# A change to a kernel

A Trainium2 kernel in raw Bass. Each change is traced through the code before it is run; then its result is given, and at the end why.

## The inputs

From the reference program:

~~~python
D_MODEL = 2048
BATCH = 1
SEQ = 256
DEPTH = 2
DEC_BATCH = 1
DEC_SEQ = 64
PAST_LEN = 512
CHUNK = 64
QBLOCK = 128
HEAD_DIM = 64
MIX_WIDTH = D_MODEL
GROUP_WIDTH = MIX_WIDTH // 4
A_HEADS = GROUP_WIDTH // HEAD_DIM
A_KV_HEADS = 2
A_WINDOW = 128
A_WIN_CHUNKS = A_WINDOW // CHUNK
B_HEADS = 4
B_QK_DIM = 64
B_V_DIM = GROUP_WIDTH // B_HEADS
C_HEADS = 8
C_Q_RANK = 384
C_KV_RANK = 128
C_NOPE = 64
C_ROPE = 32
C_V_DIM = GROUP_WIDTH // C_HEADS
ROPE_THETA = 10000.0
D_HEADS = 8
D_HEAD_DIM = GROUP_WIDTH // D_HEADS
D_FF = 4 * D_MODEL
PLE_DIM = 256
NORM_EPS = 1e-6
NEG = -1e30
IN_SPLITS = (A_HEADS * HEAD_DIM, A_KV_HEADS * HEAD_DIM, A_KV_HEADS * HEAD_DIM,
             B_HEADS * 2 * B_QK_DIM, B_HEADS * 2 * B_QK_DIM, B_HEADS * B_V_DIM,
             C_Q_RANK, C_KV_RANK, C_ROPE,
             D_HEADS * D_HEAD_DIM, D_HEADS * D_HEAD_DIM, D_HEADS * D_HEAD_DIM, D_HEADS)
IN_WIDTH = sum(IN_SPLITS)
kernel_name = 'hybrid_stream_encoder_step'
~~~

The reference program's inputs, by name, type and shape:

~~~text
x_prompt: float32 [1, 256, 2048]
x_sample: float32 [1, 64, 2048]
p_prompt: float32 [2, 1, 256, 256]
p_sample: float32 [2, 1, 64, 256]
cache_a_k: float32 [2, 1, 128, 2, 64]
cache_a_v: float32 [2, 1, 128, 2, 64]
cache_b_k: float32 [2, 1, 512, 4, 2, 64]
cache_b_v: float32 [2, 1, 512, 4, 128]
cache_c_kv: float32 [2, 1, 512, 128]
cache_c_krope: float32 [2, 1, 512, 32]
cache_d_k: float32 [2, 1, 512, 8, 64]
cache_d_v: float32 [2, 1, 512, 8, 64]
cache_d_logf: float32 [2, 1, 512, 8]
g_mix: float32 [2, 2048]
w_in: float32 [2, 2048, 4392]
a_gq: float32 [2, 64]
a_gk: float32 [2, 64]
a_sinks: float32 [2, 8]
b_gq: float32 [2, 64]
b_gk: float32 [2, 64]
b_lq1: float32 [2, 64]
b_lk1: float32 [2, 64]
b_lq2: float32 [2, 64]
b_lk2: float32 [2, 64]
b_gout: float32 [2, 128]
c_gcq: float32 [2, 384]
c_wq_up: float32 [2, 384, 768]
c_gckv: float32 [2, 128]
c_wkv_up: float32 [2, 128, 1024]
c_gqn: float32 [2, 64]
c_gkn: float32 [2, 64]
c_gqr: float32 [2, 32]
c_gkr: float32 [2, 32]
d_gq: float32 [2, 64]
d_gk: float32 [2, 64]
d_bf: float32 [2, 8]
w_out: float32 [2, 2048, 2048]
g_mlp: float32 [2, 2048]
w_up: float32 [2, 2048, 8192]
w_down: float32 [2, 8192, 2048]
g_ple: float32 [2, 2048]
w_ple: float32 [2, 256, 2048]
w_ple_gate: float32 [2, 2048, 2048]
~~~

## The kernel

This version passes the check below. Parts that the changes do not touch are left out, as marked.

~~~python
import concourse.bass as bass
from concourse import mybir
from contextlib import ExitStack
DM, SEQ, DSEQ, PAST, DEPTH = 2048, 256, 64, 512, 2
TOK = SEQ + DSEQ
CHUNK, WINDOW = 64, 128
HD = 64
ROPE, CQR, CKVR = 32, 384, 128
FF, PLE = 8192, 256
EPS = 1e-6
NEG = -1e30
KB = DM // 128
UK = 2
RING = 4
FG = FF // DM
W_A, W_B, W_CL, W_CR, W_D, W_F = 0, 768, 2304, 2816, 2848, 4384
CEXT, DEXT = HD + ROPE, HD + 2
KEYS = PAST + DSEQ
ALLK = KEYS + SEQ
# ... lines 20 to 30 left out
MAPS = 4
def items_of(group):
    return [((0, 1), 0, 128), ((2, 3), 128, 128)] if group == "B" else [((m,), m * HD, HD) for m in range(MAPS)]
ITEMS = [(j, maps, col, w) for j, g in enumerate(GROUPS) for maps, col, w in items_of(g)]
N_ITEMS = len(ITEMS)
N_MAPS = MAPS * len(GROUPS)
def build(nc, I, O):
    f32 = mybir.dt.float32
    ALU, ACT, AX = mybir.AluOpType, mybir.ActivationFunctionType, mybir.AxisListType
# ... lines 40 to 52 stand in the diff
        gains = sb("gains", [128, 3, KB])
        ones = sb("ones", [128, 128])
        eps = sb("eps", [128, 1])
# ... lines 56 to 71 stand in the diff
        fcum = sb("fcum", [128, 7, 8])
        fsm = sb("fsm", [128, 8, 24])
        mx = sb("mx", [128, N_MAPS, 3])
        sums = sb("sums", [128, N_MAPS, 3])
        sm = sb("sm", [128, N_MAPS, 3])
# ... lines 77 to 92 stand in the diff
        ident = table[:, T_ID:T_ID + 128]
        tri = table[:, T_TRI:T_TRI + 128]
# ... lines 95 to 98 left out
            return vec[:, VOFF[name]:VOFF[name] + w]
        raw_loaded = [sem(f"raw_loaded{i}") for i in range(RING)]
# ... lines 101 to 109 stand in the diff
        inv_ready = sem("inv_ready")
        sig_in = sem("sig_in")
        sig_ready = sem("sig_ready")
# ... lines 113 to 140 left out
        hid_copied = sem("hid_copied")
# ... lines 142 to 147 left out
        pleT_copied = sem("pleT_copied")
# ... lines 149 to 151 left out
        x_loaded = sem("x_loaded")
        x_full = sem("x_full")
        x_copied = sem("x_copied")
        y_full = sem("y_full")
        y_copied = sem("y_copied")
        cleared = sem("cleared")
        pe_passed = sem("pe_passed")
        pool_passed = sem("pool_passed")
# ... lines 160 to 165 stand in the diff
        SLOPE_A = [2.0 ** -(h + 1) for h in range(8)]
        SLOPE_B = [2.0 ** -(2 * (h + 1)) for h in range(4)]
# ... lines 168 to 183 left out
        PREP_BASE, _t = {}, [0, 0]
# ... lines 185 to 226 left out
        def values(j, col, w, t):
            g, hh = GROUPS[j], j % 2
            if g == "C":
                return vtok[:, t, col:col + w]
            if t < 4:
                return vtok[:, t, 0:HD] if g == "A" else vtok[:, t, col:col + w]
            tile = {4: 2, 5: 0, 6: 1}[t]
            if g == "A":
                return proj[:, tile, 640 + hh * HD:640 + (hh + 1) * HD]
# ... lines 236 to 252 stand in the diff
            sp.dma_start(arena[0:DSEQ, 0:DM], I["x_sample"][0, :, :]).then_inc(x_loaded, 16)
            with sp.Fori(0, DEPTH) as l:
                w_in = I["w_in"]
                chunk(l, 0, w_in, 0, W_A, 512, 2)
                chunk(l, 2, w_in, 0, W_A + 512, 256, 4)
                for c in range(3):
                    chunk(l, 3 + 2 * c, w_in, 0, W_B + 512 * c, 512, 2)
                chunk(l, 9, w_in, 0, W_CL, 512, 2)
                load(l, 11, 0, 16 * 32, w_in[l, :, W_CR:W_D].rearrange("(a p) n -> p a n", p=128))
                load(l, 11, 1, 16 * 8, w_in[l, :, W_F:W_F + 8].rearrange("(a p) n -> p a n", p=128))
                for hh in range(2):
                    for half in range(2):
                        c0 = hh * 384 + half * 192
                        load(l, 11, 2 + 3 * hh + half, 576,
                             I["c_wq_up"][l, :, c0:c0 + 192].rearrange("(a p) n -> p a n", p=128))
# ... lines 268 to 284 stand in the diff
                             hid[:, :, :].rearrange("p a b -> p (a b)")[:, tile * DM:(tile + 1) * DM]).then_inc(x_loaded, 16)
            sp.wait_ge(y_copied, 12)
            sp.dma_start(O["y_sample"][0, :, :], arena[0:DSEQ, 0:DM]).then_inc(x_loaded, 16)
            sp.wait_ge(x_loaded, 96)
# ... lines 289 to 291 left out
        def _(pool):
            def hold(s, value):
                pool.wait_ge(s, value)
# ... lines 295 to 307 stand in the diff
                with nc.allow_non_contiguous_dma("feature-major gains"):
                    for i, name in enumerate(("g_mix", "g_mlp", "g_ple")):
                        pool.dma_start(gains[:, i, :], I[name][l, :].rearrange("(a p) -> p a", p=128)).then_inc(vec_loaded, 16)
                pool.dma_start(flog[:, 0:4, :], I["cache_d_logf"][l, 0, :, :].rearrange("(t p) h -> p t h", p=128))\
                    .then_inc(fc_loaded, 16)
                def loads(j):
# ... lines 314 to 316 left out
                    if g == "A":
                        pool.dma_start(kcache[:, 3, 0:HD], I["cache_a_k"][l, 0, :, hh, :]).then_inc(kc_loaded, 16)
                    elif g in "BD":
                        src = (I["cache_b_k"][l, 0].rearrange("(t p) h c d -> p t (h c d)", p=128) if g == "B"
                               else I["cache_d_k"][l, 0].rearrange("(t p) h d -> p t (h d)", p=128))
                        pool.dma_start(kcache[:, :, :], src[:, :, hh * 256:(hh + 1) * 256]).then_inc(kc_loaded, 16)
                    elif hh == 0:
                        pool.dma_start(kcache[:, :, 0:CKVR], I["cache_c_kv"][l, 0].rearrange("(t p) d -> p t d", p=128))\
                            .then_inc(kc_loaded, 16)
                        pool.dma_start(kcache[:, :, CKVR:CKVR + ROPE],
                                       I["cache_c_krope"][l, 0].rearrange("(t p) d -> p t d", p=128)).then_inc(kc_loaded, 16)
                    hold(job_out, l * 8 + j + 1)
                    if g == "A":
                        pool.dma_start(vtok[:, 3, 0:HD], I["cache_a_v"][l, 0, :, hh, :]).then_inc(vc_loaded, 16)
                    elif g in "BD":
                        src = (I["cache_b_v"][l, 0].rearrange("(t p) h d -> p t (h d)", p=128) if g == "B"
                               else I["cache_d_v"][l, 0].rearrange("(t p) h d -> p t (h d)", p=128))
                        pool.dma_start(vtok[:, 0:4, :], src[:, :, hh * 256:(hh + 1) * 256]).then_inc(vc_loaded, 16)
                def store(dst, src):
                    pool.dma_start(dst, src).then_inc(stored, 16)
# ... lines 337 to 341 left out
                def stored_group(n):
                    pool.wait_ge(stored, 16 * (l * N_STORED + STORED[n]))
                    pool.sem_inc(proj_free, 1)
# ... lines 345 to 372 left out
                loads(7)
                stored_group(3)
# ... lines 375 to 380 stand in the diff
        VC = [1, 2, 3, 4, 4, 4, 5, 6]
        @block.tensor
        def _(pe):
            mm = nc.tensor.matmul
            def hold(s, value):
                pe.wait_ge(s, value)
                pe.sem_inc(pe_passed, 1)
# ... lines 388 to 410 stand in the diff
            def w_in_chunk(l, c, no, first=False):
                n0, units, nk, ncol, _ = c
                half = no % 2
# ... lines 414 to 420 stand in the diff
                            wv = w[:, 0:16 * n].rearrange("p (a n) -> p a n", a=16)
                            for k in range(nk):
                                last = mm(ps[:, 4 * half + t, 32 * u:32 * u + n], xg[:, k * TOK + t * 128:k * TOK + t * 128 + 128],
                                          wv[:, k, :], start=(k == 0), stop=(k == nk - 1))
                        else:
                            wv = w[:, 0:nk * ncol].rearrange("p (a n) -> p a n", a=nk)
                            for k in range(nk):
                                kk = u * nk + k
# ... lines 429 to 432 left out
                    last.then_inc(unit_used, 1)
            def tr(out, in_):
                return nc.tensor.transpose(out, in_, ident[0:in_.shape[0], 0:in_.shape[0]])
            def prep(l, j):
                g = GROUPS[j] if j != "lat" else None
                for i, (what, m) in enumerate(PREP[j]):
# ... lines 439 to 442 left out
                    if what in ("q", "cq", "kn", "ckvn"):
                        src = {"q": lambda t: query_src(j, m, t), "kn": lambda t: new_key_src(j, m, t),
# ... lines 445 to 448 left out
                        tr(ps[0:w, b, o:o + 128], src(0)[:, :])
                        tr(ps[0:w, b, o + 128:o + 256], src(1)[:, :])
                        s = 0 if o else 256
                        tr(ps[0:w, b, s:s + DSEQ], src(2)[0:DSEQ, :]).then_inc(prep_full, 1)
                    else:
                        for t in range(3 if g == "A" else 0, 4):
                            src = kcache[:, t, 0:CKVR] if what == "ckvc" else cached_key_src(j, m, t)
                            last = tr(ps[0:src.shape[1], b, t * 128:(t + 1) * 128], src)
                        last.then_inc(prep_full, 1)
            def latents(l, j):
                hh = j - 4
                n = PREP_BASE["lat"]
                a, d = prep_waits(l, "lat", len(PREP["lat"]))
                hold(prep_copied[0], a)
                hold(prep_copied[1], d)
                if hh:
                    hold(hid_copied, l * 16 + 2 * j)
                w = [unit(l, 11, 2 + 3 * hh + i)[:, 0:576].rearrange("p (a n) -> p a n", a=3) for i in range(2)]
                for t in range(3):
                    for i in range(2):
                        for k in range(3):
                            last = mm(ps[:, t, i * 192:(i + 1) * 192], cqT[:, k * TOK + t * 128:k * TOK + t * 128 + 128],
# ... lines 471 to 473 left out
                    else:
                        last.then_inc(unit_used, 2)
# ... lines 476 to 485 left out
                last.then_inc(unit_used, 1)
# ... lines 487 to 564 left out
            for k in range(KB):
# ... lines 566 to 569 left out
                tr(ps[:, k % 8, 256:TOK], arena[0:DSEQ, k * 128:(k + 1) * 128]).then_inc(x_full, 1)
            pe.sem_inc(unit_used, RING)
            with pe.Fori(0, DEPTH) as l:
                hold(half_free, l * CHUNKS + 2)
                for g in "ABCD":
# ... lines 575 to 591 left out
                    if g == "D":
# ... lines 593 to 595 left out
                        for tiles in ([0, 1, 2, 3, 4], [5, 6]):
                            for n, t in enumerate(tiles):
                                rows = DSEQ if t == 4 else 128
# ... lines 599 to 602 left out
                    for j in [jj for jj, gg in enumerate(GROUPS) if gg == g]:
                        if g == "C":
                            latents(l, j)
                        if j % 2 or g in "CD":
                            if g != "C":
                                hold(hid_copied, l * 16 + 2 * j)
# ... lines 609 to 613 left out
                        prep(l, j)
                        attention(l, j)
# ... lines 616 to 632 stand in the diff
                for fb in range(2):
                    for t, o, n in ((0, 0, 128), (1, 128, 128), (2, 256, DSEQ)):
                        last = tr(ps[:, 4 + fb, o:o + n], otmp[0:n, t, fb * 128:(fb + 1) * 128])
                last.then_inc(pleT_full, 1)
# ... lines 637 to 651 stand in the diff
                        rms_feature(l, 2, 1)
            hold(half_free, DEPTH * CHUNKS + 2)
# ... lines 654 to 672 left out
        def sq_views(name):
            out, at = [], 0
# ... lines 675 to 678 left out
        def prep_target(j, what, m, b):
# ... lines 680 to 686 left out
            if what == "q":
                return qT[0:K, m, :], ps[0:K, b, 0:TOK]
            if what == "kn":
                return kT[0:K, m, PAST:ALLK], ps[0:K, b, 0:TOK]
            k0 = PAST - cached_keys(GROUPS[j])
            return kT[0:K, m, k0:PAST], ps[0:K, b, k0:PAST]
        def scale_of(g):
            return CEXT ** -0.5 if g == "C" else HD ** -0.5
# ... lines 695 to 704 stand in the diff
            def norm(l, name):
                n = l * N_NORM + NORM[name] + 1
                for (src, t, h, w, _), dst in zip(norm_views(name), sq_views(name)):
                    last = A(dst, src, ACT.Square)
# ... lines 709 to 711 left out
                for _, t, h, w, o in norm_views(name):
                    lo, hi = spans.get(w, (o, o))
# ... lines 714 to 717 left out
            def prep(l, j):
                for i in range(0, len(PREP[j]), 2):
                    what, m = PREP[j][i]
                    act.wait_ge(prep_full, l * N_PREP + prep_no(j, i) + 1)
                    dst, src = prep_target(j, what, m, i % 8)
                    A(dst, src, ACT.Copy).then_inc(prep_copied[0], 1)
# ... lines 724 to 739 left out
            def attention(l, j):
# ... lines 741 to 743 left out
                for it in its:
# ... lines 745 to 749 left out
                    A(probT[:, 384:384 + nb * 64], ps[:, 5, 0:nb * 64], ACT.Copy)
                    A(probT[0:DSEQ, 384 + nb * 64:448 + nb * 64], ps[0:DSEQ, 5, nb * 64:nb * 64 + 64], ACT.Copy)\
# ... lines 752 to 755 left out
                for fb in range(2):
# ... lines 757 to 766 stand in the diff
                for j, g in enumerate(GROUPS):
# ... lines 768 to 772 left out
                    if j == 4:
# ... lines 774 to 776 left out
                        A(fsm[:, 2, :], fsm[:, 1, :], ACT.Exp, scale=-1.0).then_inc(fz_act, 1)
# ... lines 778 to 780 left out
                    if g == "C":
                        hh = j - 4
                        for i in range(0, 7, 2):
                            if i < 6:
                                act.wait_ge(lat_full, l * 16 + 8 * hh + 2 + i + 1)
                            else:
                                act.wait_ge(unit_used, l * UNITS + LAT0 + 3 * hh + 3 + RING)
                            b = 3 + i if i < 5 else i - 5
                            src = ps[:, b, :].rearrange("p (m d) -> p m d", m=MAPS)
                            A(kext[:, i, :, 0:HD], src[:, :, 0:HD], ACT.Copy)
                            A(vtok[:, i, :].rearrange("p (m d) -> p m d", m=MAPS), src[:, :, HD:128], ACT.Copy)\
# ... lines 792 to 795 left out
                    if j == 6:
                        act.wait_ge(proj_copied, l * N_WIN + 10)
# ... lines 798 to 819 stand in the diff
            STEPS = 1024
            count = [0]
# ... lines 822 to 828 stand in the diff
            def add(out, a, b):
                return V.tensor_tensor(out, a, b, ALU.add)
            def squares_pass(l, chunks):
# ... lines 832 to 837 stand in the diff
                    if i == 0:
                        dve.wait_ge(proj_free, l * 4 + "ABCD".index(g) + 1)
                    for t in range(3):
                        if t < 2:
                            dve.wait_ge(proj_full, l * 2 * N_WIN + 2 * no + t + 1)
                        else:
                            dve.wait_ge(unit_used, l * UNITS + n0 + units + RING)
# ... lines 845 to 874 left out
            def prep(l, j):
                for i in range(1, len(PREP[j]), 2):
                    what, m = PREP[j][i]
                    dve.wait_ge(prep_full, l * N_PREP + prep_no(j, i) + 1)
                    dst, src = prep_target(j, what, m, i % 8)
                    V.tensor_copy(dst, src).then_inc(prep_copied[1], 1)
            def bias_and_max(l, it):
                j, maps, _, _ = ITEMS[it]
                g, hh = GROUPS[j], j % 2
                for m in maps:
# ... lines 885 to 903 left out
                    if g == "A":
                        sink = v("a_sinks")[:, q:q + 1].broadcast_to([128, 3])
                        done(V.tensor_tensor(mx[:, q, :], mx[:, q, :], sink, ALU.max))
                        V.tensor_tensor(es[:, q, :], sink, mx[:, q, :], ALU.subtract).then_inc(sink_ready, 1)
                    V.tensor_scalar(sm[:, q, :], mx[:, q, :], -scale_of(g), None, ALU.mult).then_inc(shift_ready, 1)
            def attention(l, j):
# ... lines 910 to 912 left out
                for it in its:
# ... lines 914 to 917 left out
                    dve.wait_ge(probs_ready, l * N_MAPS + j * MAPS + maps[-1] + 1)
# ... lines 919 to 935 left out
                    V.tensor_copy(probT[:, 0:384], ps[:, 4, 0:384]).then_inc(probT_copied[1], 1)
# ... lines 937 to 954 left out
            def block_done(l, n0, no, m, units=8):
                if m < 3:
                    dve.wait_ge(bank_full, l * 3 * CHUNKS + 3 * no + m + 1)
                else:
                    dve.wait_ge(unit_used, l * UNITS + n0 + units + RING)
            def add_chunk(l, n0, no, half, blk):
# ... lines 961 to 965 left out
                last.then_inc(half_free, 1)
            V.memset(ps[:, :, :], 0.0).then_inc(x_copied, 1)
            dve.sem_inc(job_out, 1)
            dve.wait_ge(cleared, 1)
            for k in range(KB):
                dve.wait_ge(x_full, k + 1)
                last = V.tensor_copy(x[:, k, :], ps[:, k % 8, 0:TOK])
                if k < KB - 1:
                    last.then_inc(x_copied, 1)
# ... lines 975 to 981 stand in the diff
                dve.wait_ge(vec_loaded, 16 * N_VEC * (l + 1))
                V.tensor_scalar(v("a_sinks"), v("a_sinks"), HD ** 0.5, None, ALU.mult)
                V.tensor_scalar(v("b_gout"), v("b_gout"), vec[:, VOFF["lam_init"] + 1:VOFF["lam_init"] + 2], None, ALU.mult)
                mul(otmp[:, 0, 0:HD], v("b_lq1"), v("b_lk1"))
                done(mul(otmp[:, 0, HD:2 * HD], v("b_lq2"), v("b_lk2")))
# ... lines 987 to 991 left out
                for j, g in enumerate(GROUPS):
# ... lines 993 to 1000 left out
                    if j == 4:
# ... lines 1002 to 1017 left out
                        V.tensor_scalar(d, u, 1.0, 1e-30, ALU.subtract, ALU.add).then_inc(fz_ready, 1)
# ... lines 1019 to 1030 left out
                    if g == "C":
                        hh = j - 4
                        for t in range(3):
                            if t < 2:
                                dve.wait_ge(lat_full, l * 16 + 8 * hh + t + 1)
                            else:
                                dve.wait_ge(unit_used, l * UNITS + LAT0 + 3 * hh + 2 + RING)
                            V.tensor_copy(qext[:, t, :, :], ps[:, t, 0:MAPS * CEXT].rearrange("p (m d) -> p m d", m=MAPS))\
                                .then_inc(lat_copied[1], 1)
                        for i in (1, 3, 5):
                            dve.wait_ge(lat_full, l * 16 + 8 * hh + 2 + i + 1)
                            b = 3 + i if i < 5 else i - 5
                            src = ps[:, b, :].rearrange("p (m d) -> p m d", m=MAPS)
# ... lines 1044 to 1070 left out
                    if g == "D":
# ... lines 1072 to 1078 left out
                        nk = proj[:, :, 512 + hh * 256:768 + hh * 256].rearrange("p t (m d) -> p t m d", m=MAPS)
# ... lines 1080 to 1083 left out
                        V.tensor_scalar(K[:, :, :, HD], fcum[:, :, sel], -(HD ** 0.5), None, ALU.mult)
                        V.memset(K[:, :, :, HD + 1], 1.0)
                        V.memset(Q[:, :, :, HD], 1.0)
                        V.tensor_scalar(Q[:, 0:2, :, HD + 1], fcum[:, 5:7, sel], HD ** 0.5, None, ALU.mult)
                        V.tensor_scalar(Q[:, 2:3, :, HD + 1], fcum[:, 4:5, sel], HD ** 0.5, None, ALU.mult)\
                            .then_inc(ext_ready, 1)
# ... lines 1090 to 1121 stand in the diff
                def finish(b):
                    dve.wait_ge(sig_ready, l * 16 + b + 1)
                    done(mul(plout[:, b, :], t1[:, b % 2, :], plout[:, b, :]))
                    last = add(x[:, b, :], x[:, b, :], plout[:, b, :])
                    if b % 4 == 3:
# ... lines 1127 to 1135 stand in the diff
                dve.wait_ge(half_free, (l + 1) * CHUNKS + 2)
            hflat = hid[:, :, :].rearrange("p a b -> p (a b)")
            for i in range(12):
# ... lines 1139 to 1141 left out
                dst = hflat[:, t * DM + q * 512:t * DM + (q + 1) * 512] if t < 2 else arena[0:DSEQ, q * 512:(q + 1) * 512]
# ... lines 1143 to 1152 left out
def constants():
# ... lines 1154 to 1167 left out
    half = ROPE // 2
    inv = np.float32(10000.0) ** (-np.arange(half, dtype=np.float32) / np.float32(half))
    for tile, first in enumerate((0, 128, PAST)):
# ... lines 1171 to 1175 left out
def kernel(**inputs):
# ... lines 1177 to 1180 left out
    arrays, I, O = {}, {}, {}
    for name, a in {**inputs, **constants()}.items():
        a = np.ascontiguousarray(a)
        arrays[f"in_{name}"] = a
        I[name] = nc.dram_tensor(f"in_{name}", a.shape, mybir.dt.from_np(a.dtype), kind="ExternalInput").ap()
    for name, shape in OUTS:
        O[name] = nc.dram_tensor(f"out_{name}", shape, mybir.dt.float32, kind="ExternalOutput").ap()
# ... lines 1188 to 1190 left out
~~~

## The check

Each version is built for the chip and then run in the instruction-level simulator with its race detector on. The run must end, and the outputs must be finite and agree with the reference within bounds. A version can fail by a data race, a semaphore race, a deadlock, NaN or inf, wrong values, a read of memory that it has not written, or a refusal by the build. The simulator fills memory that was never written with NaN and refuses most reads of bytes that still belong to an earlier tile.

## Change 1, to the kernel above

~~~diff
--- before.py
+++ after.py
@@ -40,13 +40,25 @@
     X = AX.X
     ctx = ExitStack()
     with ctx:
-        def sb(name, shape):
-            return ctx.enter_context(nc.sbuf_tensor(name, shape, f32))
+        f32r = mybir.dt.float32r
+        top = [nc.sbuf_base + (-nc.sbuf_base) % 64]
+        def sb(name, shape, dtype=f32, at=None):
+            words = 1
+            for n in shape[1:]:
+                words *= n
+            if at is None:
+                at = top[0]
+                top[0] += 4 * (words + (-words) % 8)
+            return nc.alloc_sbuf_tensor_at(name, shape, dtype, offset=at)
         def sem(name):
             return ctx.enter_context(nc.semaphore(name))
         x = sb("x", [128, KB, TOK])
+        at = top[0]
         xg = sb("xg", [128, KB * TOK + 64])
+        xhi = sb("xhi", [128, KB, TOK], f32r, at)
+        at = top[0]
         hid = sb("hid", [128, KB, TOK])
+        hhi = sb("hhi", [128, KB, TOK], f32r, at)
         ring = sb("ring", [128, RING, 1024])
         table = sb("table", [128, T_END])
         vec = sb("vec", [128, VW])
@@ -56,16 +68,6 @@
         arena = sb("arena", [128, KB * TOK])
         proj = arena[:, 0:3 * 1544].rearrange("p (t n) -> p t n", t=3)
         plout = arena[:, :].rearrange("p (b n) -> p b n", b=KB)
-        cqT = sb("cqT", [128, 3 * TOK + 64])
-        ckvT = sb("ckvT", [128, ALLK])
-        kT = sb("kT", [128, MAPS, ALLK])
-        qT = sb("qT", [128, MAPS, TOK])
-        kext = sb("kext", [128, 7, MAPS, CEXT])
-        qext = sb("qext", [128, 3, MAPS, CEXT])
-        vtok = sb("vtok", [128, 7, 256])
-        kcache = sb("kcache", [128, 4, 256])
-        prob = sb("prob", [128, 4, 960])
-        probT = sb("probT", [128, 704])
         otok = sb("otok", [128, 3, 256])
         otmp = sb("otmp", [128, 3, 256])
         flog = sb("flog", [128, 7, 8])
@@ -77,16 +79,37 @@
         es = sb("es", [128, 8, 3])
         rinv = sb("rinv", [128, N_MAPS, 3])
         ssq = sb("ssq", [128, 64])
+        root = sb("root", [128, 64])
         rstd = sb("rstd", [128, 64])
         lam = sb("lam", [128, 8])
         rtok = sb("rtok", [128, 3])
         rroot = sb("rroot", [128, TOK])
-        root = sb("root", [128, 64])
         rfeat = sb("rfeat", [128, TOK])
         acc = sb("acc", [128, TOK + 64])
         t0 = sb("t0", [128, 2, TOK])
         t1 = sb("t1", [128, 2, TOK])
-        pleT = sb("pleT", [128, 2, TOK])
+        pleh = sb("pleh", [128, 2, TOK], f32r)
+        plel = sb("plel", [128, 2, TOK], f32r)
+        region = top[0]
+        cqT = sb("cqT", [128, 3 * TOK + 64])
+        ckvT = sb("ckvT", [128, ALLK])
+        kT = sb("kT", [128, MAPS, ALLK])
+        qT = sb("qT", [128, MAPS, TOK])
+        kext = sb("kext", [128, 7, MAPS, CEXT])
+        qext = sb("qext", [128, 3, MAPS, CEXT])
+        vtok = sb("vtok", [128, 7, 256])
+        kcache = sb("kcache", [128, 4, 256])
+        prob = sb("prob", [128, 4, 960])
+        probT = sb("probT", [128, 704])
+        end, top[0] = top[0], region
+        cqT_pad = cqT[:, 3 * TOK:]
+        whi = sb("whi", [128, RING, 1024], f32r)
+        wlo = sb("wlo", [128, RING, 1024], f32r)
+        at = top[0]
+        xlo = sb("xlo", [128, KB, TOK], f32r)
+        htmp = sb("htmp", [128, 2, 4, TOK], f32r, at)
+        hlo = sb("hlo", [128, KB, TOK], f32r)
+        assert max(end, top[0]) <= nc.sbuf_usable_end
         sq = prob[:, :, :].rearrange("p a b -> p (a b)")
         ps = ctx.enter_context(nc.psum_tensor("ps", [128, 8, 512], f32))
         psf = ps[:, :, :].rearrange("p b n -> p (b n)")
@@ -101,9 +124,11 @@
         unit_used = sem("unit_used")
         bank_full = sem("bank_full")
         half_free = sem("half_free")
-        relu_ready = sem("relu_ready")
         hid_ready = sem("hid_ready")
         gained = sem("gained")
+        split_ready = sem("split_ready")
+        hi_ready = sem("hi_ready")
+        lo_ready = sem("lo_ready")
         acc_ready = sem("acc_ready")
         rms_summed = sem("rms_summed")
         rms_ready = sem("rms_ready")
@@ -160,6 +185,7 @@
         step = sem("dve_step")
         block = ctx.enter_context(nc.Block())
         UNITS, TAIL0 = 400, 76
+        TAIL = UNITS - TAIL0
         SLOT = UNITS // RING
         CHUNKS = 44
         N_RMS = 2 + FG
@@ -236,17 +262,21 @@
             return proj[:, tile, 1024 + hh * 256 + col:1024 + hh * 256 + col + w]
         @block.sync
         def _(sp):
-            def load(l, q4, u, dst_cols, src):
+            def load(l, q4, u, dst_cols, src, tail=False):
                 s = u % RING
-                sp.wait_ge(unit_used, l * UNITS + 4 * q4 + u + 1)
+                if tail:
+                    sp.wait_ge(lo_ready, l * TAIL + 4 * q4 + u + 1 - TAIL0 - RING)
+                else:
+                    sp.wait_ge(unit_used, l * UNITS + 4 * q4 + u + 1)
                 dst = ring[:, s, 0:dst_cols]
                 if len(src.shape) == 3:
                     dst = dst.rearrange("p (a n) -> p a n", a=src.shape[1])
                 sp.dma_start(dst, src).then_inc(raw_loaded[s], 16)
-            def chunk(l, q4, w, rows, cols, ncol, kb):
+            def chunk(l, q4, w, rows, cols, ncol, kb, tail=False):
                 for u in range(KB // kb):
                     src = w[l, bass.ds(rows + u * kb * 128, kb * 128), bass.ds(cols, ncol)]
-                    load(l, q4, u, kb * ncol, src.rearrange("(a p) n -> p a n", p=128))
+                    load(l, q4, u, kb * ncol, src.rearrange("(a p) n -> p a n", p=128),
+                         tail and u >= RING if tail == "first" else tail)
             for tile in range(2):
                 sp.dma_start(hid[:, :, :].rearrange("p a b -> p (a b)")[:, tile * DM:(tile + 1) * DM],
                              I["x_prompt"][0, tile * 128:(tile + 1) * 128, :]).then_inc(x_loaded, 16)
@@ -268,17 +298,19 @@
                     load(l, 11, 4 + 3 * hh, 512, I["c_wkv_up"][l, :, hh * 512:(hh + 1) * 512])
                 for c in range(3):
                     chunk(l, 13 + 2 * c, w_in, 0, W_D + 512 * c, 512, 2)
-                with sp.Fori(0, 4) as c:
-                    chunk(l, 19 + 2 * c, I["w_out"], 0, 512 * c, 512, 2)
+                chunk(l, 19, I["w_out"], 0, 0, 512, 2, "first")
+                with sp.Fori(1, 4) as c:
+                    chunk(l, 19 + 2 * c, I["w_out"], 0, 512 * c, 512, 2, True)
                 with sp.Fori(0, FG) as g:
                     with sp.Fori(0, 4) as c:
-                        chunk(l, 27 + 16 * g + 2 * c, I["w_up"], 0, DM * g + 512 * c, 512, 2)
+                        chunk(l, 27 + 16 * g + 2 * c, I["w_up"], 0, DM * g + 512 * c, 512, 2, True)
                     with sp.Fori(0, 4) as c:
-                        chunk(l, 35 + 16 * g + 2 * c, I["w_down"], DM * g, 512 * c, 512, 2)
+                        chunk(l, 35 + 16 * g + 2 * c, I["w_down"], DM * g, 512 * c, 512, 2, True)
                 for c in range(4):
-                    load(l, 91, c, 1024, I["w_ple"][l, :, 512 * c:512 * (c + 1)].rearrange("(a p) n -> p a n", p=128))
+                    load(l, 91, c, 1024, I["w_ple"][l, :, 512 * c:512 * (c + 1)].rearrange("(a p) n -> p a n", p=128),
+                         True)
                 with sp.Fori(0, 4) as c:
-                    chunk(l, 92 + 2 * c, I["w_ple_gate"], 0, 512 * c, 512, 2)
+                    chunk(l, 92 + 2 * c, I["w_ple_gate"], 0, 512 * c, 512, 2, True)
             for tile in range(2):
                 sp.wait_ge(y_copied, 4 * (tile + 1))
                 sp.dma_start(O["y_prompt"][0, tile * 128:(tile + 1) * 128, :],
@@ -295,13 +327,13 @@
                 pool.sem_inc(pool_passed, 1)
             pool.dma_start(table[:, :], I["table"]).then_inc(table_loaded, 16)
             pool.sem_inc(proj_free, 1)
-            for t, val in ((ones[:, :], 1.0), (eps[:, :], EPS), (xg[:, KB * TOK:], 0.0), (cqT[:, 3 * TOK:], 0.0),
+            for t, val in ((ones[:, :], 1.0), (eps[:, :], EPS), (xg[:, KB * TOK:], 0.0), (cqT_pad, 0.0),
                            (acc[:, TOK:], 0.0), (mx[:, :, :], 0.0), (flog[:, :, :], 0.0)):
                 nc.gpsimd.memset(t, val)
             nc.gpsimd.memset(sums[:, :, :], 1.0).then_inc(cleared, 1)
             with pool.Fori(0, DEPTH) as l:
                 hold(job_out, l * 8 + 1)
-                hold(gained, l * 48 + 1)
+                hold(half_free, l * CHUNKS + 2)
                 for name, w in VECS:
                     src = I[name][l, :] if name != "lam_init" else I["lam_init"][l, :]
                     pool.dma_start(vec[:, VOFF[name]:VOFF[name] + w], src.partition_broadcast(128)).then_inc(vec_loaded, 16)
@@ -375,6 +407,11 @@
                 hold(job_out, l * 8 + 9)
                 pool.dma_start(otmp[:, 0:2, :], I["p_prompt"][l, 0].rearrange("(t p) n -> p t n", p=128)).then_inc(ple_loaded, 16)
                 pool.dma_start(otmp[0:DSEQ, 2, :], I["p_sample"][l, 0]).then_inc(ple_loaded, 16)
+                with pool.Fori(0, TAIL // RING) as u4:
+                    for s in range(RING):
+                        hold(hi_ready, l * TAIL + RING * u4 + s + 1)
+                        nc.gpsimd.tensor_tensor(wlo[:, s, :], ring[:, s, :], whi[:, s, :].bitcast(f32), ALU.subtract)\
+                            .then_inc(lo_ready, 1)
             hold(stored, 16 * N_STORED * DEPTH)
         N_VEC = len(VECS) + 3
         KC = [1, 2, 3, 4, 6, 6, 7, 8]
@@ -388,23 +425,34 @@
             def unit(l, q4, u):
                 hold(raw_loaded[u % RING], 16 * (l * SLOT + q4 + u // RING + 1))
                 return ring[:, u % RING, :]
-            def gemm_chunk(l, q4, half, chunk_no, units, nk, src, before_unit=None, before_last=None):
+            def tail_unit(l, q4, u):
+                hold(lo_ready, l * TAIL + 4 * q4 + u + 1 - TAIL0)
+                return [w[:, u % RING, :].rearrange("p (a n) -> p a n", a=UK) for w in (whi, wlo)]
+            def product(out, w, k, m, x2, start, stop):
+                (hi, lo), (xh, xl), cols = w, x2, slice(m * 128, (m + 1) * 128)
+                mm(out, lo[:, k, cols], xh, start=start, stop=False)
+                mm(out, hi[:, k, cols], xl, start=False, stop=False)
+                return mm(out, hi[:, k, cols], xh, start=False, stop=stop)
+            def gemm_chunk(l, q4, half, chunk_no, src, before_unit=None, before_last=None):
+                units, nk = KB // UK, UK
                 hold(half_free, l * CHUNKS + chunk_no + 1)
                 for u in range(units):
-                    w = unit(l, q4, u).rearrange("p (a n) -> p a n", a=nk)
+                    w = tail_unit(l, q4, u)
                     if before_unit:
                         before_unit(u)
                     for m in range(4):
                         if m == 3 and u == 0 and before_last:
                             before_last()
                         for k in range(nk):
-                            last = mm(ps[:, 4 * half + m, 0:TOK], w[:, k, m * 128:(m + 1) * 128], src(u * nk + k),
-                                      start=(u == 0 and k == 0), stop=(u == units - 1 and k == nk - 1))
+                            last = product(ps[:, 4 * half + m, 0:TOK], w, k, m, src(u * nk + k),
+                                           u == 0 and k == 0, u == units - 1 and k == nk - 1)
                         if u == units - 1 and m < 3:
                             last.then_inc(bank_full, 1)
                     last.then_inc(unit_used, 1)
-            def xg_block(k):
-                return xg[:, k * TOK:(k + 1) * TOK]
+            def x_block(k):
+                return xhi[:, k, :], xlo[:, k, :]
+            def hid_block(k):
+                return hhi[:, k, :], hlo[:, k, :]
             def rms_feature(l, p, half):
                 hold(acc_ready, l * 3 + p + 1)
                 mm(ps[:, 4 * half + 3, 0:TOK], ones[:, :], acc[:, 0:TOK], start=True, stop=True).then_inc(rms_summed, 1)
@@ -414,7 +462,7 @@
                 for u in range(units):
                     w = unit(l, n0 // 4, (n0 % 4) + u)
                     if first:
-                        hold(gained, l * 48 + min(KB, (u + 1) * nk + 1) + 1)
+                        hold(gained, l * KB + min(KB, (u + 1) * nk + 1))
                     for t in range(3):
                         if ncol == 40:
                             n = (32, 8)[u]
@@ -616,17 +664,18 @@
                 hold(hid_copied, (l + 1) * 16)
                 with pe.Fori(0, 2) as c2:
                     for h in range(2):
-                        gemm_chunk(l, 19 + 4 * c2 + 2 * h, h, c2 * 2 + h, 8, 2, lambda k: hid[:, k, :])
+                        gemm_chunk(l, 19 + 4 * c2 + 2 * h, h, c2 * 2 + h, hid_block,
+                                   before_unit=lambda u: hold(split_ready, l * 48 + 2 * u + 2))
                 with pe.Fori(0, FG) as g:
                     for c in range(4):
-                        gemm_chunk(l, 27 + 16 * g + 2 * c, c % 2, 4 + 8 * g + c, 8, 2, xg_block,
-                                   before_unit=(lambda u: hold(gained, l * 48 + 16 + 2 * u + 3)) if c == 0 else None,
+                        gemm_chunk(l, 27 + 16 * g + 2 * c, c % 2, 4 + 8 * g + c, x_block,
+                                   before_unit=(lambda u: hold(split_ready, l * 48 + 16 + 2 * u + 2)) if c == 0 else None,
                                    before_last=(lambda: hold(rms_ready, l * N_RMS + g + 2)) if c == 1 else None)
                         if c == 0:
                             hold(half_free, l * CHUNKS + 8 * g + 6)
                             rms_feature(l, 1, 1)
                     for c in range(4):
-                        gemm_chunk(l, 35 + 16 * g + 2 * c, c % 2, 8 + 8 * g + c, 8, 2, lambda k: hid[:, k, :],
+                        gemm_chunk(l, 35 + 16 * g + 2 * c, c % 2, 8 + 8 * g + c, hid_block,
                                    before_unit=(lambda u: hold(hid_ready, l * 64 + g * 16 + 2 * u + 2)) if c == 0 else None)
                 hold(ple_loaded, 32 * (l + 1))
                 hold(half_free, l * CHUNKS + 38)
@@ -637,15 +686,15 @@
                 hold(pleT_copied, l + 1)
                 for c in range(4):
                     hold(half_free, l * CHUNKS + 36 + c + 1)
-                    w = unit(l, 91, c).rearrange("p (a n) -> p a n", a=2)
+                    w = tail_unit(l, 91, c)
                     for m in range(4):
                         for k in range(2):
-                            last = mm(ps[:, 4 * (c % 2) + m, 0:TOK], w[:, k, m * 128:(m + 1) * 128], pleT[:, k, :],
-                                      start=(k == 0), stop=(k == 1))
+                            last = product(ps[:, 4 * (c % 2) + m, 0:TOK], w, k, m, (pleh[:, k, :], plel[:, k, :]),
+                                           k == 0, k == 1)
                         last.then_inc(bank_full if m < 3 else unit_used, 1)
                 for c in range(4):
-                    gemm_chunk(l, 92 + 2 * c, c % 2, 40 + c, 8, 2, xg_block,
-                               before_unit=(lambda u: hold(gained, l * 48 + 32 + 2 * u + 3)) if c == 0 else None,
+                    gemm_chunk(l, 92 + 2 * c, c % 2, 40 + c, x_block,
+                               before_unit=(lambda u: hold(split_ready, l * 48 + 32 + 2 * u + 2)) if c == 0 else None,
                                before_last=(lambda: hold(rms_ready, l * N_RMS + N_RMS)) if c == 1 else None)
                     if c == 0:
                         hold(half_free, l * CHUNKS + 42)
@@ -695,10 +744,19 @@
         @block.scalar
         def _(act):
             A = nc.scalar.activation
-            def gain_pass(l, p, done):
-                act.wait_ge(half_free, done)
+            def gain_pass(l):
+                act.wait_ge(half_free, l * CHUNKS + 2)
                 for b in range(KB):
-                    A(xg[:, b * TOK:(b + 1) * TOK], x[:, b, :], ACT.Copy, scale=gains[:, p, b:b + 1]).then_inc(gained, 1)
+                    A(xg[:, b * TOK:(b + 1) * TOK], x[:, b, :], ACT.Copy, scale=gains[:, 0, b:b + 1]).then_inc(gained, 1)
+            def upper_halves(l, n):
+                for s in range(RING):
+                    act.wait_ge(raw_loaded[s], 16 * (l * SLOT + n + 1))
+                    act.wait_ge(unit_used, l * UNITS + RING * n + s + 1)
+                    A(whi[:, s, :], ring[:, s, :], ACT.Copy).then_inc(hi_ready, 1)
+            def sigmoids(l, c):
+                for b in range(4 * c, 4 * c + 4):
+                    act.wait_ge(sig_in, l * 16 + b + 1)
+                    A(t1[:, b % 2, :], t0[:, b % 2, :], ACT.Sigmoid).then_inc(sig_ready, 1)
             def rms_root(l, n, src, dst):
                 act.wait_ge(rms_summed, l * N_RMS + n + 1)
                 A(dst, src, ACT.Sqrt, bias=eps[:, 0:1], scale=1.0 / DM).then_inc(rms_ready, 1)
@@ -757,10 +815,9 @@
                     act.wait_ge(oT_full, l * 16 + 2 * j + fb + 1)
                     A(hid[:, 2 * j + fb, :], ps[:, 7 - fb, 0:TOK], ACT.Copy).then_inc(hid_copied, 1)
             act.wait_ge(cleared, 1)
-            act.sem_inc(gained, 1)
             with act.Fori(0, DEPTH) as l:
                 act.wait_ge(vec_loaded, 16 * N_VEC * (l + 1))
-                gain_pass(l, 0, l * CHUNKS + 2)
+                gain_pass(l)
                 rms_root(l, 0, ps[:, 3, 0:3], rroot[:, 0:3])
                 act.wait_ge(proj_copied, l * N_WIN + 2)
                 norm(l, "A")
@@ -798,22 +855,22 @@
                         norm(l, "D")
                     prep(l, j)
                     attention(l, j)
-                gain_pass(l, 1, l * CHUNKS + 6)
+                with act.Fori(0, 8) as i:
+                    upper_halves(l, 19 + i)
                 with act.Fori(0, FG) as g:
-                    for c in range(4):
-                        for m in range(4):
-                            if c == 0 and m == 0:
-                                rms_root(l, 1 + g, ps[:, 7, 0:TOK], rroot[:, :])
-                            if m < 3:
-                                act.wait_ge(relu_ready, l * 48 + g * 12 + c * 3 + m + 1)
-                            else:
-                                act.wait_ge(half_free, l * CHUNKS + 2 + 4 + 8 * g + c + 1)
-                            A(hid[:, 4 * c + m, :], t0[:, m % 2, :], ACT.Square).then_inc(hid_ready, 1)
-                gain_pass(l, 2, l * CHUNKS + 38)
-                rms_root(l, 1 + FG, ps[:, 7, 0:TOK], rroot[:, :])
-                for b in range(KB):
-                    act.wait_ge(sig_in, l * 16 + b + 1)
-                    A(t1[:, b % 2, :], t0[:, b % 2, :], ACT.Sigmoid).then_inc(sig_ready, 1)
+                    with act.Fori(0, 3) as i:
+                        upper_halves(l, 27 + 16 * g + i)
+                    rms_root(l, 1 + g, ps[:, 7, 0:TOK], rroot[:, :])
+                    with act.Fori(3, 16) as i:
+                        upper_halves(l, 27 + 16 * g + i)
+                for i in range(9):
+                    upper_halves(l, 91 + i)
+                    if i and i % 2 == 1 and i > 2:
+                        c = (i - 3) // 2
+                        if c == 0:
+                            rms_root(l, 1 + FG, ps[:, 7, 0:TOK], rroot[:, :])
+                        sigmoids(l, c)
+                sigmoids(l, 3)
         @block.vector
         def _(dve):
             V = nc.vector
@@ -822,7 +879,7 @@
             def done(ins):
                 count[0] += 1
                 ins.then_inc(step, 1)
-                dve.wait_ge(step, here[0] * STEPS + count[0])
+                dve.wait_ge(step, here[0] + count[0])
             here = [None]
             def mul(out, a, b):
                 return V.tensor_tensor(out, a, b, ALU.mult)
@@ -832,6 +889,16 @@
                 dve.wait_ge(half_free, l * CHUNKS + 2 + chunks)
                 done(mul(hid[:, :, :], x[:, :, :], x[:, :, :]))
                 V.tensor_reduce(acc[:, 0:TOK], hid[:, :, :].rearrange("p b t -> p t b"), X, ALU.add).then_inc(acc_ready, 1)
+            def gain_split(l, p, chunks):
+                dve.wait_ge(half_free, l * CHUNKS + 2 + chunks)
+                for b in range(0, KB, 2):
+                    for i in range(2):
+                        last = V.tensor_scalar(xhi[:, b + i, :], x[:, b + i, :], gains[:, p, b + i:b + i + 1], None, ALU.mult)
+                    done(last)
+                    for i in range(2):
+                        V.scalar_tensor_tensor(out=xlo[:, b + i, :], in0=x[:, b + i, :], scalar=gains[:, p, b + i:b + i + 1],
+                                               in1=xhi[:, b + i, :].bitcast(f32), op0=ALU.mult, op1=ALU.subtract)\
+                            .then_inc(split_ready, 1)
             def w_in_chunks(l, g):
                 for i, (n0, units, nk, ncol, c0) in enumerate(WIN[g]):
                     no = WIN_NO[g] + i
@@ -975,7 +1042,7 @@
             last.then_inc(half_free, 2)
             dve.wait_ge(half_free, 2)
             with dve.Fori(0, DEPTH) as l:
-                here[0] = l
+                here[0] = l * STEPS
                 count[0] = 0
                 squares_pass(l, 0)
                 w_in_chunks(l, "A")
@@ -1090,32 +1157,53 @@
                     prep(l, j)
                     attention(l, j)
                 assert count[0] < STEPS - 40
+                dve.wait_ge(hid_copied, (l + 1) * 16)
+                for b in range(0, KB, 4):
+                    done(V.tensor_copy(htmp[:, b // 4 % 2, :, :], hid[:, b:b + 4, :]))
+                    done(V.tensor_tensor(hlo[:, b:b + 4, :], hid[:, b:b + 4, :], htmp[:, b // 4 % 2, :, :].bitcast(f32), ALU.subtract))
+                    V.tensor_copy(hhi[:, b:b + 4, :], htmp[:, b // 4 % 2, :, :].bitcast(f32)).then_inc(split_ready, 4)
                 with dve.Fori(0, 2) as c2:
                     for h in range(2):
                         add_chunk(l, TAIL0 + 16 * c2 + 8 * h, c2 * 2 + h, h, c2 * 8 + h * 4)
+                gain_split(l, 1, 4)
                 squares_pass(l, 4)
+                UP_STEPS = 2 * KB - 4
                 with dve.Fori(0, FG) as g:
+                    here[0] = l * STEPS + g * UP_STEPS
+                    at0 = count[0]
                     dve.wait_ge(rms_ready, l * N_RMS + g + 2)
                     V.reciprocal(rfeat[:, :], rroot[:, :]).then_inc(inv_ready, 1)
                     dve.wait_ge(inv_ready, l * (FG + 1) + g + 1)
                     for c in range(4):
                         for m in range(4):
                             block_done(l, TAIL0 + 32 + 64 * g + 8 * c, 4 + 8 * g + c, m)
-                            if c or m >= 2:
-                                dve.wait_ge(hid_ready, l * 64 + g * 16 + 4 * c + m - 1)
-                            last = V.scalar_tensor_tensor(out=t0[:, m % 2, :], in0=ps[:, 4 * (c % 2) + m, 0:TOK], scalar=0.0,
-                                                          in1=rfeat[:, :], op0=ALU.max, op1=ALU.mult)
-                            last.then_inc(relu_ready if m < 3 else half_free, 1)
+                            ins = V.scalar_tensor_tensor(out=t0[:, m % 2, :], in0=ps[:, 4 * (c % 2) + m, 0:TOK], scalar=0.0,
+                                                         in1=rfeat[:, :], op0=ALU.max, op1=ALU.mult)
+                            if m < 3:
+                                done(ins)
+                            else:
+                                ins.then_inc(half_free, 1)
+                                dve.wait_ge(half_free, l * CHUNKS + 2 + 4 + 8 * g + c + 1)
+                            mul(hhi[:, 4 * c + m, :], t0[:, m % 2, :], t0[:, m % 2, :])
+                            done(mul(t1[:, m % 2, :], t0[:, m % 2, :], t0[:, m % 2, :]))
+                            V.tensor_tensor(hlo[:, 4 * c + m, :], t1[:, m % 2, :], hhi[:, 4 * c + m, :].bitcast(f32),
+                                            ALU.subtract).then_inc(hid_ready, 1)
+                    assert count[0] - at0 == UP_STEPS
                     for c in range(4):
                         add_chunk(l, TAIL0 + 64 + 64 * g + 8 * c, 8 + 8 * g + c, c % 2, 4 * c)
-                squares_pass(l, 4 + 8 * FG)
+                here[0] = l * STEPS
+                count[0] += (FG - 1) * UP_STEPS
                 dve.wait_ge(pleT_full, l + 1)
-                V.tensor_copy(pleT[:, :, :], ps[:, 4:6, 0:TOK]).then_inc(pleT_copied, 1)
+                done(V.tensor_copy(pleh[:, :, :], ps[:, 4:6, 0:TOK]))
+                V.tensor_tensor(plel[:, :, :], ps[:, 4:6, 0:TOK], pleh[:, :, :].bitcast(f32), ALU.subtract)\
+                    .then_inc(pleT_copied, 1)
+                gain_split(l, 2, 4 + 8 * FG)
                 for c in range(4):
                     for m in range(4):
                         block_done(l, TAIL0 + 288 + c, 36 + c, m, 1)
                         last = V.tensor_copy(plout[:, 4 * c + m, :], ps[:, 4 * (c % 2) + m, 0:TOK])
                     last.then_inc(half_free, 1)
+                squares_pass(l, 4 + 8 * FG)
                 dve.wait_ge(rms_ready, l * N_RMS + N_RMS)
                 V.reciprocal(rfeat[:, :], rroot[:, :]).then_inc(inv_ready, 1)
                 dve.wait_ge(inv_ready, (l + 1) * (FG + 1))
@@ -1127,9 +1215,11 @@
                         last.then_inc(half_free, 1)
                 for b in range(KB):
                     c, m = b // 4, b % 4
+                    if b and m == 0:
+                        finish(b - 1)
                     block_done(l, TAIL0 + 292 + 8 * c, 40 + c, m)
                     mul(t0[:, b % 2, :], ps[:, 4 * (c % 2) + m, 0:TOK], rfeat[:, :]).then_inc(sig_in, 1)
-                    if b:
+                    if m:
                         finish(b - 1)
                 finish(KB - 1)
                 V.memset(lam[:, 7:8], 0.0).then_inc(step, STEPS - count[0])
~~~

### Trace

1. Hunks in order.
- `sb` places tensors by hand; `xhi` lies on `xg`, `hhi` on `hid`.
- The attention buffers move to `region`; `whi`, `wlo`, `xlo`/`htmp`, `hlo` lie on them; `pleh`/`plel` replace `pleT`.
- `relu_ready` goes; `split_ready`, `hi_ready`, `lo_ready` come; `TAIL` = 324.
- SP: tail loads wait on `lo_ready`.
- Pool: holds `half_free`; new loop writes `wlo`.
- PE: three float32r matmuls per product; new `gained` and `split_ready` values.
- ACT: `upper_halves`, `sigmoids`; the first `gained` increment goes.
- DVE: `here` rescaled, `gain_split`, `hid` split, squares, ple split, moved `squares_pass` and `finish`.

2. Layout in words from `region`. Attention: cqT 0–1024, ckvT –1856, kT –5184, qT –6464, kext –9152, qext –10304, vtok –12096, kcache –13120, prob –16960, probT –17664. Tail: whi 0–4096, wlo –8192, xlo –13312 (htmp 8192–10752), hlo –18432. Growth is 768 + 640 words, 5632 bytes. `T_END` and `VW` are left out, so no total can be formed.

3. Ring reuse. Can a load overwrite a slot still being split? Units 76–79 wait on `unit_used` 77–80, which starts at 4, so units 72–75 are consumed. Unit 80 waits `lo_ready` 1 (unit 76 split), unit 200 waits 121, unit 399 waits 320 (unit 395). Layer 1 unit 0 waits `unit_used` 401: PE used unit 396, after holding `lo_ready` 321. `whi` of unit n waits `unit_used` n+1, so unit n−4 is consumed; `wlo` follows `hi_ready`. All 324 tail units fill 1024 columns. The slots are guarded.

4. First tail writes over attention buffers. `upper_halves(l, 19)` follows ACT's `act.wait_ge(oT_full, l * 16 + 2 * j + fb + 1)` for j = 7, the last PE work of attention. `htmp` and `hlo` follow `dve.wait_ge(hid_copied, (l + 1) * 16)`. In layer 1 Pool's cache loads into `vtok` and `kcache`, over `xlo`, follow `hold(half_free, l * CHUNKS + 2)` = 46, the last gate chunk finished. No overlap in time appears.

5. Counts. `split_ready` gains 4×4 + 16 + 16 = 48 per layer; PE's 2u+2 = 2 and 4 are both met by the single first increment of 4, from DVE alone. `gained` gains 16 per layer and PE waits `l * KB + min(KB, …)`, one lower than before, matching the removed increment. `done` in the up loop: 3 + 4 per c, 28 = `UP_STEPS`; `here` steps by 28 per g and `count` then adds 84. About 155 steps are added; the attention count is left out.

6. Up phase, g = 0. ACT splits rows 27, 28, 29, then `rms_root`. Row 29 waits for units 112–115, the second half of chunk c = 0, which needs no root. PE then holds `half_free` 6, sums into bank 7, and c = 1 holds `rms_ready` before m = 3. For g = 3 rows 75–77 behave alike. The removed waits on `relu_ready` and `hid_ready` guarded `t0` between ACT and DVE; both sides are now DVE, with `done(ins)` or the `half_free` wait between write and read. The phase advances.

7. Gate phase. Row 94 (i = 3) waits for units 372–375, gate chunk 0. Then `rms_root`; PE's sum needs `half_free` 42 and the moved `squares_pass`, both of which DVE reaches without ACT. `sigmoids(l, 0)` needs `sig_in` 4, from `unit_used` 380, already met. Row 97 needs chunk 2, hence `half_free` 43 from `finish(3)`, now placed before `block_done` at b = 4. Row 99 needs `half_free` 44 from `finish(7)` at b = 8, after `sigmoids(l, 1)`. No cycle forms.

8. DVE neighbours. `hlo` reads `hhi`, written two instructions earlier, with `done(mul(t1…))` between; the Trainium skill, "VectorE: DVE Perf Modes", says an intervening operation or a semaphore removes the stale read. `hhi` overwrites `hid` only after the `done` on the subtract. `htmp` slot 0 is rewritten at b = 8, two `done` waits after its reader. `xlo` overwrites `htmp` after `half_free` 6. `squares_pass` writes `hid` after `half_free` 6 and 38, when PE has finished with `hhi`. These hold, the `htmp` case resting on queue order plus later completions.

9. Operand legality. Pool touches SBUF only. `plel` takes one PSUM input. Outputs are 320 columns, within a bank, and each bank's group has one `start`. On float32r outputs from ACT, DVE and Pool the Trainium skill does not say; this stays open.

10. Who writes each name before it is read. `xg[:, 0:5120]` is rewritten by `gain_pass` each layer; its pad lies beyond `xhi`. `hid` is rewritten by `squares_pass` and by attention. `xhi`, `xlo`, `hhi`, `hlo`, `whi`, `wlo`, `pleh`, `plel` are each written under their own name first. That leaves `cqT_pad`, words 960–1024. Pool's memset writes it once, before `pool.Fori(0, DEPTH)`. In layer 0, `A(whi[:, s, :], ring[:, s, :], ACT.Copy)` with s = 0 writes words 0–1024, pad included, 81 times. Is the pad rewritten in layer 1? The printed code has no second memset; the prep target for "cq" is left out, while the printed targets for "q" and "kn" copy `TOK` columns per block, which would be 0–960. `latents` reads `cqT[:, k * TOK + t * 128:k * TOK + t * 128 + 128]`; for k = 2, t = 2 that is 896–1024. In layer 0 the pad holds zeros written as `cqT`. In layer 1 words 960–1024 were last written as `whi`. The values are finite weights and reach only output partitions 64–127 of the sample tile, so the numbers may survive, but the read is of bytes belonging to another tensor, on every schedule.

11. Weighing. Semaphores balance and no deadlock or unordered access was found. A build refusal over space, float32r outputs or the step budget is possible and would come first, but no printed line shows it. The pad read of step 10 occurs on every schedule, at job 4 of layer 1. A pass would need the simulator to accept that read of hand-placed aliased bytes, or a left-out line to clear the pad again. The forecast is a refused read of `cqT[:, 960:1024]`.

Verdict before the run: it reads memory that it has not written, or goes out of bounds (chance of passing: 36 in 100).

### Result

The version read memory that it had not written, or went out of bounds.

~~~text
RuntimeError: Attempt to read data for sbuf tensor cqT_83 (id: 40) accessed memory that's potentially conflicting with
  - whi_93 (line 52, 
~~~

## Trying a fix

Step 10 found this fault. The message, cut after `line 52,`, names a read of `cqT_83` against `whi_93`: the pad, words 960–1024 under `whi` slot 0. The pad needs clearing under its own name in every layer, without extra SBUF; DVE can do it before `squares_pass(l, 0)`.

~~~diff
--- before.py
+++ after.py
@@ -328,5 +328,5 @@
             pool.dma_start(table[:, :], I["table"]).then_inc(table_loaded, 16)
             pool.sem_inc(proj_free, 1)
-            for t, val in ((ones[:, :], 1.0), (eps[:, :], EPS), (xg[:, KB * TOK:], 0.0), (cqT_pad, 0.0),
+            for t, val in ((ones[:, :], 1.0), (eps[:, :], EPS), (xg[:, KB * TOK:], 0.0),
                            (acc[:, TOK:], 0.0), (mx[:, :, :], 0.0), (flog[:, :, :], 0.0)):
                 nc.gpsimd.memset(t, val)
@@ -1045,4 +1045,5 @@
                 here[0] = l * STEPS
                 count[0] = 0
+                V.memset(cqT_pad, 0.0)
                 squares_pass(l, 0)
                 w_in_chunks(l, "A")
~~~

Each layer now writes the pad as `cqT`, after DVE's wait for the previous layer's last gate chunk, so every `whi` use is over. `latents` holds `prep_copied[1]`, raised by later DVE copies, which likely orders the memset before the read. No count or address changes. Layer 0 ran through its tail, so the remaining risks are numerical agreement, the race detector and a second conflict in layer 1 that this read hid. Chance of passing: 77 in 100.

The patched version passed the check.

The run confirms the clearing of the pad and shows no second fault; the patched version was not run on a chip. `V.memset(cqT_pad, 0.0)` restores the zeros in each layer, so the patch cures the fault. It adds no wait and gives up no part of the change. That `hold(prep_copied[1], d)` covers the memset rests on the left-out `prep_waits`, a guess marked likely, and the passing run agrees. The `xg` pad lies beyond `xhi` and needs no mending.

## Why change 1 failed

The rule comes from the check: most reads under one name of bytes last written under another are refused, this matmul's among them. Before the change `cqT` had its own storage, so one memset before the layer loop lasted for both layers. Harm on a chip is unclear: the stale words are weight values feeding output partitions 64–127 of the sample tile, which the printed copy carries into `qext`. The printed transposes in `prep` take only rows `[0:DSEQ]` of the sample tile, but `query_src` and other lines on `qext` are left out, so whether those rows reach an output is not shown (not run).

The trace in hindsight. Step 10 decided it. It rested on a left-out line, the prep target for "cq"; the message gives no addresses, but the patch, which rewrites only the pad, agrees that nothing else rewrites the pad in layer 1. Its remark that the numbers may survive is not run. Step 4's ordering after `oT_full` and step 5's step budget also leaned on left-out attention lines. The build accepted the kernel, which settles the doubts of steps 2 and 9 on space and float32r outputs. The step budget is settled by the passing run, not by `assert count[0] < STEPS - 40`, which reserves 40 steps where 155 follow. Step 5's 155 counts every printed `done` after attention, of which the change adds 137. The patched version, which mends only the pad, passed in the simulator, consistent with the counts of steps 3 and 5 to 8.

To carry over. When a change places new tensors over old ones by address, list every part of the old tensors that is initialised once outside the layer loop, such as a zeroed pad. Where a new tensor covers it, check that it is written again under its own name, ordered after the new tensor's last use and before its first read in the second trip.
